# A change to a kernel

A Trainium2 kernel in Tile. Each change is traced through the code before it is run; then its result is given, and at the end why.

## The inputs

From the reference program:

~~~python
D_MODEL = 2048
BATCH = 1
SEQ = 1024
DEPTH = 1
DEC_BATCH = 8
DEC_SEQ = 16
PAST_LEN = 1024
CHUNK = 64
Q_BLOCK = 128
D_MIX = D_MODEL
D_POOL = D_MIX // 2
POOL_WINDOWS = (2, 4, 8, 16)
N_POOL_GROUPS = len(POOL_WINDOWS)
POOL_GROUP = D_POOL // N_POOL_GROUPS
POOL_HIST = max(POOL_WINDOWS) - 1
N_HEADS = 8
D_NOPE = 128
D_ROPE = 64
D_V = 128
D_MLA = N_HEADS * D_V
Q_RANK = D_MODEL // 4
KV_RANK = D_MODEL // 8
D_PLE = 256
ROPE_THETA = 10000.0
EPS = 1e-6
ATTN_SCALE = (D_NOPE + D_ROPE) ** -0.5
NEG_INF = -1e30
D_IN = 2 * D_POOL + Q_RANK + KV_RANK + D_ROPE + D_MLA
SPLIT_IDX = (D_POOL, 2 * D_POOL, 2 * D_POOL + Q_RANK, 2 * D_POOL + Q_RANK + KV_RANK,
             2 * D_POOL + Q_RANK + KV_RANK + D_ROPE)
kernel_name = 'hymba_pool_mla_streaming_step'
_drawn_inputs = setup_inputs
def setup_inputs(seed: int = 0) -> dict:
    key = jax.random.key(seed)
    ks = jax.random.split(key, 32)
    f32 = jnp.float32
    def nrm(k, shape, scale=1.0):
        return jax.random.normal(k, shape, f32) * scale
    def gain(k, n):
        return 1.0 + 0.1 * jax.random.normal(k, (DEPTH, n), f32)
    return {
        'x_prompt': nrm(ks[0], (BATCH, SEQ, D_MODEL)),
        'x_sample': nrm(ks[1], (DEC_BATCH, DEC_SEQ, D_MODEL)),
        'cache_ckv': nrm(ks[2], (DEPTH, DEC_BATCH, PAST_LEN, KV_RANK)),
        'cache_krope': nrm(ks[3], (DEPTH, DEC_BATCH, PAST_LEN, D_ROPE)),
        'state_pool': nrm(ks[4], (DEPTH, DEC_BATCH, POOL_HIST, D_POOL)),
        'p_prompt': nrm(ks[5], (DEPTH, BATCH, SEQ, D_PLE)),
        'p_sample': nrm(ks[6], (DEPTH, DEC_BATCH, DEC_SEQ, D_PLE)),
        'norm_g': gain(ks[7], D_MODEL),
        'w_in': nrm(ks[8], (DEPTH, D_MODEL, D_IN), D_MODEL ** -0.5),
        'q_norm_g': gain(ks[9], Q_RANK),
        'w_uq': nrm(ks[10], (DEPTH, Q_RANK, N_HEADS * (D_NOPE + D_ROPE)), Q_RANK ** -0.5),
        'kv_norm_g': gain(ks[11], KV_RANK),
        'w_ukv': nrm(ks[12], (DEPTH, KV_RANK, N_HEADS * (D_NOPE + D_V)), KV_RANK ** -0.5),
        'q_nope_g': gain(ks[13], D_NOPE),
        'q_rope_g': gain(ks[14], D_ROPE),
        'k_nope_g': gain(ks[15], D_NOPE),
        'k_rope_g': gain(ks[16], D_ROPE),
        'w_pool': nrm(ks[17], (DEPTH, N_POOL_GROUPS, POOL_GROUP, POOL_GROUP), POOL_GROUP ** -0.5),
        'pool_scale': gain(ks[18], D_POOL),
        'w_out': nrm(ks[19], (DEPTH, D_MIX, D_MODEL), D_MIX ** -0.5),
        'ple_norm_g': gain(ks[20], D_MODEL),
        'w_ple_gate': nrm(ks[21], (DEPTH, D_MODEL, D_MODEL), D_MODEL ** -0.5),
        'b_ple_gate': nrm(ks[22], (DEPTH, D_MODEL), 0.01),
        'w_ple': nrm(ks[23], (DEPTH, D_PLE, D_MODEL), D_PLE ** -0.5),
    }
def setup_inputs(seed=0):
    import zlib
    import numpy as np
    out = dict(_drawn_inputs(seed))
    spreads = {}
    factors = {'cache_ckv': 3.057,
     'cache_krope': 5.722,
     'q_norm_g': 8.0,
     'q_nope_g': 8.0,
     'q_rope_g': 8.0,
     'k_nope_g': 8.0,
     'ple_norm_g': 3.262,
     'b_ple_gate': 53.412}
    for name, (base, spread) in spreads.items():
        noise = np.random.default_rng([zlib.crc32(name.encode()), seed]).standard_normal(out[name].shape)
        drawn = base * np.exp(spread * noise) if base else spread * noise
        out[name] = __import__('jax').numpy.asarray(drawn.astype(out[name].dtype))
    for name, factor in factors.items():
        out[name] = (out[name] * factor).astype(out[name].dtype)
    return out
~~~

## The kernel

This version passes the check below. Parts that the changes do not touch are left out, as marked.

~~~python
from contextlib import ExitStack
import concourse.bass as bass
from concourse import mybir
F32 = mybir.dt.float32
F32R = mybir.dt.float32r
I32 = mybir.dt.int32
AF = mybir.ActivationFunctionType
ALU = mybir.AluOpType
AX = mybir.AxisListType
PSUM = bass.MemoryType.PSUM
DRAM = bass.MemoryType.DRAM
D = 2048
SEQ = 1024
NB = 8
NS = 16
NTOK = SEQ + NB * NS
P = 128
KT = D // P
TB = 384
NT = NTOK // TB
HIST = 15
H = 8
DN = 128
DR = 64
QR = 512
KVR = 256
EPS = 1e-6
SCALE = (DN + DR) ** -0.5
NEG = -1e30
RSQRT_SEED = 1597463007.0
WKC = 4
GAINS = (("norm_g", KT), ("ple_norm_g", KT), ("q_norm_g", 4), ("kv_norm_g", 2), ("b_ple_gate", KT), ("pool_scale", 8),
         ("q_nope_g", 1), ("k_nope_g", 1))
class K:
    def __init__(self, tc, io):
        self.tc, self.nc, self.io = tc, tc.nc, io
        self.n = 0
        self.queue = []
    def later(self, gen):
        if next(gen, self) is not self:
            self.queue.append(gen)
    def tick(self):
        self.queue = [g for g in self.queue if next(g, self) is not self]
    def name(self, s):
        self.n += 1
        return f"{s}_{self.n}"
    def t(self, pool, shape, tag, dt=F32, **kw):
        return pool.tile(shape, dt, tag=tag, name=self.name(tag), **kw)
    def split(self, hi, lo, src, scale=None, eng=None):
        nc = self.nc
        eng = eng or nc.vector
        if scale is None:
            nc.scalar.activation(hi, src, AF.Copy)
            eng.tensor_tensor(lo, src, hi, ALU.subtract)
        else:
            nc.scalar.activation(hi, src, AF.Copy, scale=scale)
            eng.scalar_tensor_tensor(lo, src, scale, hi, ALU.mult, ALU.subtract)
    def mm3(self, out, sh, sl, mh, ml, start, stop):
        mm = self.nc.tensor.matmul
        mm(out, sh, mh, start=start, stop=False)
        mm(out, sl, mh, start=False, stop=False)
        self.last = mm(out, sh, ml, start=False, stop=stop)
    def rsqrt(self, pool, y, v, tag):
        ve = self.nc.vector
        shape = list(y.shape)
        a = self.t(pool, shape, tag + "a")
        ve.tensor_scalar(y.bitcast(I32), v.bitcast(I32), -0.5, RSQRT_SEED, ALU.mult, ALU.add)
        for _ in range(3):
            ve.tensor_tensor(a[:], y, y, ALU.mult)
            ve.scalar_tensor_tensor(a[:], a[:], -0.5, v, ALU.mult, ALU.mult)
            ve.scalar_tensor_tensor(y, a[:], 1.5, y, ALU.add, ALU.mult)
    def spread(self, pool, ps, out, r):
        nc = self.nc
        n = r.shape[1]
        rb = self.t(pool, [P, n, P], "sq")
        nc.vector.tensor_copy(rb[:], r[:].unsqueeze(2).to_broadcast([P, n, P]))
        for j in range(n):
            nc.tensor.transpose(ps[:, j * P:(j + 1) * P], rb[:, j, :], self.ident[:])
        nc.scalar.activation(out[:], ps[:, :n * P], AF.Copy)
def load_w(k, wp, src, chunks=range(KT // WKC), scales=None, bufs=5):
    nc = k.nc
    out = {}
    for c in chunks:
        raw = k.t(wp, [P, WKC, P], "wraw", bufs=3)
        nc.sync.dma_start(raw[:], src[:, c * WKC:(c + 1) * WKC, :])
        hi = k.t(wp, [P, WKC, P], "wh", F32R, bufs=bufs)
        lo = k.t(wp, [P, WKC, P], "wl", F32R, bufs=bufs)
        if scales is None:
            k.split(hi[:], lo[:], raw[:])
        else:
            for j in range(WKC):
                kt = c * WKC + j
                k.split(hi[:, j, :], lo[:, j, :], raw[:, j, :], scales[:, kt:kt + 1])
        out[c] = (hi, lo)
    return out
def project(k, ps, w, xh, xl, kts=range(KT)):
    for i, kt in enumerate(kts):
        hi, lo = w[kt // WKC]
        j = kt % WKC
        k.mm3(ps, hi[:, j, :], lo[:, j, :], xh[:, i, :], xl[:, i, :], i == 0, i == len(kts) - 1)
def phase1(k, sc):
    tc, nc, io = k.tc, k.nc, k.io
    es, left = ExitStack(), ExitStack()
    ap = [left.enter_context(tc.tile_pool(name="p1a", bufs=1, reuse_waits="tile")),
          es.enter_context(tc.tile_pool(name="p1b", bufs=1, side="right", reuse_waits="tile"))]
    wp = es.enter_context(tc.tile_pool(name="p1w", bufs=1, side="right", reuse_waits="tile"))
    rp = es.enter_context(tc.tile_pool(name="p1r", bufs=1, side="right", reuse_waits="tile"))
    mp = es.enter_context(tc.tile_pool(name="p1m", bufs=1, space=PSUM, reuse_waits="tile"))
    xh, xl = zip(*[[k.t(ap[t > 0], [P, KT, TB], f"A{t}{x}", F32R) for x in "hl"] for t in range(NT)])
    R = [k.t(rp, [P, TB], f"R{t}") for t in range(NT)]
    def mm_bank():
        return k.t(mp, [P, 512], "mm", bufs=4)
    def aux_bank():
        return k.t(mp, [P, 512], "aux", bufs=2)
    cts = [("ckv", 20), ("ckv", 21), ("kr", 0)] + [("cq", 16 + i) for i in range(4)]
    cts += [("gp", 8 + i) for i in range(8)] + [("u", i) for i in range(8)]
    def weights(kind, ct):
        if kind != "kr":
            return load_w(k, wp, io["w_in"][ct])
        out = []
        for c in range(KT // WKC):
            raw = k.t(wp, [P, WKC, DR], "wraw", bufs=3)
            nc.sync.dma_start(raw[:], io["w_kr"][:, c * WKC:(c + 1) * WKC, :])
            hl = k.t(wp, [P, WKC, P], "wh", F32R, bufs=5)
            k.split(hl[:, :, :DR], hl[:, :, DR:], raw[:])
            out.append(hl)
        return out
    k.ones = k.t(k.cp, [P, P], "ones")
    nc.vector.memset(k.ones[:], 1.0)
    nc.scalar.activation(k.ones[:], k.ones[:], AF.Copy)
    w0 = {}
    with tc.tile_pool(name="p1x", bufs=1, side="right", reuse_waits="tile") as xp:
        for t in range(NT):
            for a, b in ([(0, 1), (1, 2)] if t == 0 else [(0, 2)]) + [(j, j + 2) for j in range(2, KT, 2)]:
                raw = k.t(xp, [P, 2, TB], "xraw", bufs=4)
                nc.sync.dma_start(raw[:, :b - a, :], io["xT"][t][:, a:b, :])
                if t == 0 and a % WKC == 0:
                    w0.update(load_w(k, wp, io["w_in"][cts[0][1]], [a // WKC]))
                if t == 0 and a == 0:
                    consts(k)
                for i in range(a, b):
                    k.split(xh[t][:, i, :], xl[t][:, i, :], raw[:, i - a, :], k.norm_g[:, i:i + 1])
    nc.sync.dma_start(k.ident[:], io["ident"])
    stats = [(k.t(rp, [P, 3, 4], f"part{t}"), k.t(rp, [P, 3], f"ssq{t}"), k.t(rp, [P, 3], f"inv{t}")) for t in range(NT)]
    def row_factor(xp, t, j):
        part, v, r = stats[t]
        for i in range(4):
            raw = k.t(xp, [P, D // 4], "xnat", bufs=3)
            nc.scalar.dma_start(raw[:], io["xN"][3 * t + j][:, i * D // 4:(i + 1) * D // 4])
            nc.scalar.activation(raw[:], raw[:], AF.Square, accum_out=part[:, j, i:i + 1])
        if j == 2:
            nc.vector.tensor_reduce(v[:], part[:], AX.X, ALU.add)
            nc.vector.tensor_scalar(v[:], v[:], 1.0 / D, EPS, ALU.mult, ALU.add)
            k.rsqrt(xp, r[:], v[:], "rs")
            yield
            yield
            yield
            k.spread(xp, aux_bank(), R[t], r)
    def latent_factor(lp, kind, t, acc):
        yield
        yield
        a = aux_bank()
        for j in range(3):
            nc.tensor.matmul(a[:, j:j + 1], acc[:, j * P:(j + 1) * P], k.ones[:, :1], start=True, stop=True)
        r = stats[t][2]
        v = k.t(lp, [P, 3], "lv")
        s = k.t(lp, [P, 3], "ls")
        nc.vector.tensor_tensor(v[:], r[:], r[:], ALU.mult)
        nc.vector.scalar_tensor_tensor(v[:], a[:, :3], 1.0 / (KVR if kind == "ckv" else QR), v[:], ALU.mult, ALU.mult)
        nc.vector.tensor_scalar_add(v[:], v[:], EPS)
        k.rsqrt(lp, s[:], v[:], "lrs")
        nc.vector.tensor_tensor(s[:], s[:], r[:], ALU.mult)
        yield
        yield
        out = k.t(lp, [P, TB], "srow")
        k.spread(lp, aux_bank(), out, s)
        nc.sync.dma_start(sc["s_" + kind][t][:], out[:])
    def gated(pool, kind, n, t, w):
        ps = mm_bank()
        project(k, ps[:, :TB], w, xh[t], xl[t])
        k.tick()
        ev = k.t(pool, [P, TB], "ev", bufs=3)
        nc.vector.tensor_tensor(ev[:], ps[:, :TB], R[t][:], ALU.mult)
        nc.scalar.activation(ev[:], ev[:], AF.Silu)
        nc.sync.dma_start(sc[kind][t][:, n, :], ev[:])
    with tc.tile_pool(name="p1c", bufs=1, side="right", reuse_waits="tile") as lp:
        kc = k.t(lp, [P, 9, DR], "kc")
        ks = k.t(lp, [P, 9, DR], "ks")
        rope_tables(k, lp, kc, ks, io["k_rope_g2"], 1.0)
        acc = {}
        for i, (kind, ct) in enumerate(cts[:7]):
            w, wn = (w0 if i == 0 else wn), weights(*cts[i + 1])
            for t in range(NT):
                ps = mm_bank()
                if kind == "kr":
                    for kt in range(KT):
                        st = w[kt // WKC][:, kt % WKC, :]
                        nc.tensor.matmul(ps[:, :TB], st, xh[t][:, kt, :], start=kt == 0, stop=False)
                        nc.tensor.matmul(ps[:, :TB], st, xl[t][:, kt, :], start=False, stop=kt == KT - 1)
                    k.tick()
                    k.later(rope_key(k, lp, aux_bank, ps, R[t], kc, ks, t, sc))
                    continue
                project(k, ps[:, :TB], w, xh[t], xl[t])
                k.tick()
                for j in range(6 * i + 2 * t, min(6 * i + 2 * t + 2, 9)):
                    k.later(row_factor(lp, *divmod(j, 3)))
                first = ct in (20, 16)
                last = ct in (21, 19)
                n = ct - (20 if kind == "ckv" else 16)
                ev = k.t(lp, [P, TB], "ev", bufs=3)
                nc.scalar.activation(ev[:], ps[:, :TB], AF.Copy)
                nc.sync.dma_start(sc[kind][t][:, n, :], ev[:])
                if first:
                    acc[t] = k.t(lp, [P, TB], f"acc{t}")
                    nc.vector.tensor_tensor(acc[t][:], ev[:], ev[:], ALU.mult)
                else:
                    sq = k.t(lp, [P, TB], "sq")
                    nc.vector.tensor_tensor(sq[:], ev[:], ev[:], ALU.mult)
                    nc.vector.tensor_tensor(acc[t][:], acc[t][:], sq[:], ALU.add)
                if last:
                    k.later(latent_factor(lp, kind, t, acc[t]))
        for i in range(2):
            w, wn = wn, weights(*cts[8 + i])
            for t in range(NT):
                gated(lp, "gp", i, t, w)
    with tc.tile_pool(name="p1p", bufs=1, side="right", reuse_waits="tile") as pp:
        inv = k.t(pp, [P, 16], "inv")
        nc.sync.dma_start(inv[:], io["inv_cnt"])
        pool = Pool(k, pp, aux_bank, inv, sc)
        late = None
        for i, (kind, ct) in enumerate(cts[9:]):
            w, wn = wn, weights(*(cts[10 + i] if 10 + i < len(cts) else ("gm", 22)))
            for t in range(NT):
                if kind == "gp":
                    gated(pp, kind, ct - 8, t, w)
                    continue
                ps = mm_bank()
# ... lines 238 to 243 left out
                pool.tile(ct, t, ps, R[t])
# ... lines 245 to 250 left out
    gp = es.enter_context(tc.tile_pool(name="p1g", bufs=1, side="right", reuse_waits="tile"))
    for i in range(1, 8):
        w, wn = wn, weights("gm", 23 + i) if i < 7 else None
        for t in range(NT):
            gated(gp, "gm", i, t, w)
            if i == 7 and t == 0:
                left.close()
                yield
    es.close()
    yield
def rope_tables(k, pool, tcos, tsin, gain2, scale):
    nc, io = k.nc, k.io
    g = k.t(pool, [P, 2, DR], "ropeg")
    nc.sync.dma_start(g[:], gain2.partition_broadcast(P))
    nc.sync.dma_start(tcos[:], io["rope_cos"])
    nc.sync.dma_start(tsin[:], io["rope_sin"])
    for tab, i in ((tcos, 0), (tsin, 1)):
        gb = g[:, i:i + 1, :].to_broadcast([P, 9, DR])
        nc.vector.scalar_tensor_tensor(tab[:], tab[:], float(scale), gb, ALU.mult, ALU.mult)
def rotate(k, out, xn, tmp, c, s, eng):
    h = DR // 2
    eng.tensor_tensor(tmp[..., :h], xn[..., h:], s[..., :h], ALU.mult)
    eng.tensor_tensor(tmp[..., h:], xn[..., :h], s[..., h:], ALU.mult)
    eng.tensor_tensor(xn, xn, c, ALU.mult)
    eng.tensor_tensor(out, xn, tmp, ALU.add)
def rope_key(k, lp, aux_bank, ps, R, kc, ks, t, sc):
    nc = k.nc
    x = k.t(lp, [P, TB], "ev", bufs=3)
    nc.vector.tensor_tensor(x[:], ps[:, :TB], R[:], ALU.mult)
    yield
    a = aux_bank()
    av = a[:, :TB].rearrange("p (j c) -> p j c", j=3)
# ... lines 283 to 300 left out
    nc.sync.dma_start(k.io["krope"][:, sl, :], o[:, :, 0, :])
    yield
    yield
    b = aux_bank()
    for j in range(3):
# ... lines 306 to 309 left out
class Pool:
    def __init__(self, k, pp, aux_bank, inv, sc):
        self.k, self.pp, self.aux, self.inv, self.sc = k, pp, aux_bank, inv, sc
        self.d = {}
        self.prev = None
    def weights(self, g):
        k, pp = self.k, self.pp
        raw = k.t(pp, [P, 2, 256], "pwraw")
        k.nc.sync.dma_start(raw[:], k.io["w_pool"][g])
        self.wh = k.t(pp, [P, 2, 256], "pwh", F32R)
        self.wl = k.t(pp, [P, 2, 256], "pwl", F32R)
        k.split(self.wh[:], self.wl[:], raw[:])
    def window(self, u, n, out, w, lead=()):
        k, pp, nc = self.k, self.pp, self.k.nc
        L = n + HIST
# ... lines 325 to 338 left out
        k, pp, nc, io, sc = self.k, self.pp, self.k.nc, self.k.io, self.sc
# ... lines 340 to 366 left out
        k, pp, nc, sc = self.k, self.pp, self.k.nc, self.sc
# ... lines 368 to 383 left out
def consts(k):
    nc, io, cp = k.nc, k.io, k.cp
    n = io["gains"].shape[1]
    g = k.t(cp, [P, n], "gains")
    nc.sync.dma_start(g[:], io["gains"])
    o = 0
    for nm, w in GAINS:
        setattr(k, nm, g[:, o:o + w])
        o += w
    k.ident = k.t(cp, [P, P], "ident")
class Embed:
    def __init__(self, k, es, sc, banks, bufs=2):
        self.k, self.sc, self.banks, self.bufs = k, sc, banks, bufs
        self.at = None
        self.pl = es.enter_context(k.tc.tile_pool(name="p5a", bufs=1, side="right", reuse_waits="tile"))
        self.pp = es.enter_context(k.tc.tile_pool(name="p5p", bufs=1, space=PSUM, reuse_waits="tile"))
# ... lines 400 to 421 left out
class Shared:
    def __init__(self, k):
        self.left = ExitStack()
        pl = self.left.enter_context(k.tc.tile_pool(name="mid", bufs=1, reuse_waits="tile"))
        self.wkh = k.t(pl, [P, 2, H * DN], "wkh", F32R)
        self.wkl = k.t(pl, [P, 2, H * DN], "wkl", F32R)
    def late(self, k, es):
        pr = es.enter_context(k.tc.tile_pool(name="midr", bufs=1, side="right", reuse_waits="tile"))
        NQ = H * NS
        self.qp = k.t(pr, [P, 2, NB, NQ], "qp")
        self.qr = k.t(pr, [P, NB, NQ], "qr")
        self.lnew = k.t(pr, [P, NB, NQ], "lnew")
        self.cnw = [k.t(pr, [P, KVR + 2], f"cnw{x}", F32R) for x in "hl"]
        for tl, v in zip(self.cnw, (1.0, 0.0)):
            k.nc.scalar.activation(tl[:, KVR:], k.ones[:, :2], AF.Copy, scale=v)
def phase2(k, sc, sh, fill):
    tc, nc, io = k.tc, k.nc, k.io
    NQ = H * NS
    es = ExitStack()
    pl = es.enter_context(tc.tile_pool(name="p2a", bufs=1, reuse_waits="tile"))
    def bank(tag):
        return k.t(pp, [P, 512], tag, bufs=5 if tag == "pb" else 2)
    def raw_w(shape, src):
        raw = k.t(pl, shape, "raw", bufs=2)
        nc.sync.dma_start(raw[:], src)
        return raw
    def latent(nm, j, n, g, sfx="", bufs=2):
        t, cols = blk(j)
        pool = pl if nm == "ckv" and not sfx else pq
        raw = k.t(pool, [P, n, P], "raw" + nm + sfx, bufs=bufs if nm == "ckv" else 1)
        s = k.t(pl, [P, P], "srow", bufs=2)
        nc.sync.dma_start(raw[:], sc[nm][t][:, :, cols])
        nc.sync.dma_start(s[:], sc["s_" + nm][t][:, cols])
        for i in range(n):
            nc.vector.scalar_tensor_tensor(raw[:, i, :], raw[:, i, :], g[:, i:i + 1], s[:], ALU.mult, ALU.mult)
        hi = k.t(pool, [P, n, P], nm + "h" + sfx, F32R, bufs=bufs)
        lo = k.t(pool, [P, n, P], nm + "l" + sfx, F32R, bufs=bufs)
        k.split(hi[:], lo[:], raw[:])
        if nm == "ckv":
            nc.sync.dma_start(io["ckvT"][t][:, :, cols], raw[:])
        return hi, lo, raw
    wk = (sh.wkh, sh.wkl)
    wv = (k.t(pl, [P, 2, H * DN], "wvh", F32R), k.t(pl, [P, 2, H * DN], "wvl", F32R))
    def load_kv(c):
        sl = slice((c % 2) * 512, (c % 2 + 1) * 512)
        w = (wk, wv)[c // 2]
        k.split(w[0][:, :, sl], w[1][:, :, sl], raw_w([P, 2, 512], io["w_kv"][:, :, c * 512:(c + 1) * 512])[:])
# ... lines 469 to 490 left out
    def halves(x, r):
        for c in range(2):
            hs = slice(4 * c, 4 * c + 4)
            nc.vector.tensor_tensor(x[:, hs, :], x[:, hs, :], r[:, hs, :], ALU.mult)
# ... lines 495 to 514 left out
    def keys_out(j, kn):
        kT = k.t(pw, [P, H, P], "T", bufs=2)
        for c in range(2):
            a = bank("pt")
            for i in range(4):
                nc.tensor.transpose(a[:, i * P:(i + 1) * P], kn[:, 4 * c + i, :], k.ident[:])
            nc.scalar.activation(kT[:, 4 * c:4 * c + 4, :], a[:].rearrange("p (h d) -> p h d", h=4), AF.Copy)
        nc.sync.dma_start(sc["kT"][:, :, j * P:(j + 1) * P].rearrange("h p q -> p h q"), kT[:])
    def queries(j):
        ch, cl, _ = cq[j]
        qn = k.t(pw, [P, H, DN + DR], "qn", bufs=2)
        for g in range(4):
            ps = bank("pb")
            for rt in range(4):
                k.mm3(ps[:, :TB], ch[:, rt, :], cl[:, rt, :], wq[g][0][:, rt, :], wq[g][1][:, rt, :], rt == 0, rt == 3)
            nc.scalar.activation(qn[:, 2 * g:2 * g + 2, :], ps[:, :TB].rearrange("p (h d) -> p h d", h=2), AF.Copy)
        r, rr = inv_norms(qn[:, :, :DN], qn[:, :, DN:])
        halves(qn[:, :, :DN], r)
        qr = k.t(pw, [P, H, DR], "qr", bufs=2)
        nc.vector.tensor_tensor(qr[:], qn[:, :, DN:], rr, ALU.mult)
        tmp = k.t(pw, [P, H, DR], "qtmp")
        rotate(k, qr[:], qr[:], tmp[:], qc[:, j:j + 1, :].to_broadcast([P, H, DR]),
               qs[:, j:j + 1, :].to_broadcast([P, H, DR]), nc.vector)
        return j, qn, qr
    def queries_out(j, qn):
        pos = slice(j * P, (j + 1) * P)
        qT = k.t(pw, [P, H, P], "T", bufs=2)
        for c in range(2):
            a = bank("pt")
            for i in range(4):
                nc.tensor.transpose(a[:, i * P:(i + 1) * P], qn[:, 4 * c + i, :DN], k.ident[:])
            nc.scalar.activation(qT[:, 4 * c:4 * c + 4, :], a[:].rearrange("p (h d) -> p h d", h=4), AF.Copy, scale=gqk[:])
        if j < 8:
            nc.sync.dma_start(sc["qT"][:, :, pos].rearrange("h p q -> p h q"), qT[:])
        return qT
    def rotary_out(j, qr):
        pos = slice(j * P, (j + 1) * P)
        rT = k.t(pw, [P, 4, P], "rT")
        a = bank("pt")
        for i in range(4):
            nc.tensor.transpose(a[:, i * P:(i + 1) * P], qr[:, 2 * i:2 * i + 2, :].rearrange("p h d -> p (h d)"), k.ident[:])
        nc.vector.tensor_copy(rT[:], a[:].rearrange("p (h d) -> p h d", h=4))
        nc.sync.dma_start(sc["qrT"][:, :, pos].rearrange("(a h) p q -> (h p) a q", h=2), rT[:])
    def hl(tag, shape, src):
        hi, lo = k.t(pw, shape, tag + "h", F32R), k.t(pw, shape, tag + "l", F32R)
        k.split(hi[:], lo[:], src)
        return hi, lo
    def latent_queries(g, q):
        w = hl("sw", [P, 4, KVR], raw_w([P, 4, KVR], io["w_kT"][:, 4 * g:4 * g + 4, :])[:])
        for rt in range(2):
            ps = k.t(pp, [P, 4, P], "pb", bufs=5)
            rs = slice(rt * P, (rt + 1) * P)
            for i in range(4):
                k.mm3(ps[:, i, :], w[0][:, i, rs], w[1][:, i, rs], q[0][:, i, :], q[1][:, i, :], True, True)
            for i in range(4):
                hs = slice((4 * g + i) * NS, (4 * g + i + 1) * NS)
                nc.vector.tensor_copy(sh.qp[:, rt, :, hs], ps[:, i, :].rearrange("p (b s) -> p b s", b=NB))
    def own_keys(c8):
        ch, cl, craw = c8
        mask = k.t(pw, [P, NB], "mask")
        nc.sync.dma_start(mask[:], io["own"])
        a = bank("pt")
        for rt in range(2):
            nc.tensor.transpose(a[:, rt * P:(rt + 1) * P], craw[:, rt, :], k.ident[:])
        k.split(sh.cnw[0][:, :KVR], sh.cnw[1][:, :KVR], a[:, :KVR])
        kraw = raw_w([P, P], sc["krT2"][NT - 1][:, TB - P:])
        kst = k.t(pw, [P, P], "kst", F32R)
        nc.scalar.activation(kst[:], kraw[:], AF.Copy)
        nc.vector.tensor_tensor(kst[DR:, :], kraw[DR:, :], kst[DR:, :], ALU.subtract)
        v = k.t(pw, [P, H], "v1", bufs=2)
        r = k.t(pw, [P, H], "r1", bufs=2)
        for c in range(2):
            ps = bank("pb")
            sl = slice(c * 512, (c + 1) * 512)
            for rt in range(2):
                k.mm3(ps[:], ch[:, rt, :], cl[:, rt, :], wk[0][:, rt, sl], wk[1][:, rt, sl], rt == 0, rt == 1)
            sq = k.t(pw, [P, 4, DN], "sq")
            nc.scalar.activation(sq[:], ps[:].rearrange("p (h d) -> p h d", h=4), AF.Square)
            nc.vector.tensor_reduce(v[:, 4 * c:4 * c + 4], sq[:], AX.X, ALU.add)
        nc.vector.tensor_scalar(v[:], v[:], 1.0 / DN, EPS, ALU.mult, ALU.add)
        k.rsqrt(pw, r[:], v[:], "rs")
        for c in range(2):
            bs = slice(4 * c, 4 * c + 4)
            q = hl("sw", [P, 2, 4, NQ], sh.qp[:, :, bs, :])
            qr = hl("sq", [P, 4 * NQ], sh.qr[:, bs, :].rearrange("p b q -> p (b q)"))
            ps, ro = bank("pb"), bank("pb")
            for rt in range(2):
                k.mm3(ps[:], ch[:, rt, :], cl[:, rt, :], *[x[:, rt, :, :].rearrange("p b q -> p (b q)") for x in q],
                      rt == 0, rt == 1)
            nc.tensor.matmul(ro[:], kst[:], qr[0][:], start=True, stop=False)
            nc.tensor.matmul(ro[:], kst[:], qr[1][:], start=False, stop=True)
            for i in range(4):
                nc.vector.tensor_tensor(sh.lnew[:, 4 * c + i, :].rearrange("p (h s) -> p h s", s=NS),
                                        ps[:, i * NQ:(i + 1) * NQ].rearrange("p (h s) -> p h s", s=NS),
                                        r[:].unsqueeze(2).to_broadcast([P, H, NS]), ALU.mult)
            lv = sh.lnew[:, bs, :].rearrange("p b q -> p (b q)")
            nc.vector.tensor_tensor(lv, lv, ro[:], ALU.add)
        nc.vector.tensor_tensor(sh.lnew[:], sh.lnew[:], mask[:].unsqueeze(2).to_broadcast([P, NB, NQ]), ALU.add)
    def rotary8():
        raw = k.t(pl, [P, H, P], "raw", bufs=2)
        for i in range(2):
            nc.sync.dma_start(raw[i * DR:(i + 1) * DR], sc["qrT"][:, :, SEQ:].rearrange("h p q -> p h q"))
        for h in range(H):
            nc.gpsimd.tensor_copy(sh.qr[:, :, h * NS:(h + 1) * NS], raw[:, h, :].rearrange("p (b s) -> p b s", b=NB))
    yield
    pp = es.enter_context(tc.tile_pool(name="p2p", bufs=1, space=PSUM, reuse_waits="tile"))
    pq = es.enter_context(tc.tile_pool(name="p2c", bufs=1, reuse_waits="tile"))
    pw = es.enter_context(tc.tile_pool(name="p2b", bufs=1, reuse_waits="tile"))
    cq = {8: latent("cq", 8, 4, k.q_norm_g)}
    wq = [(k.t(pq, [P, 4, TB], f"wqh{g}", F32R), k.t(pq, [P, 4, TB], f"wql{g}", F32R)) for g in range(4)]
    for g in range(4):
        for i in range(2):
            sl = slice(2 * i, 2 * i + 2)
            k.split(wq[g][0][:, sl, :], wq[g][1][:, sl, :], raw_w([P, 2, TB], io["w_uq"][g][:, sl, :])[:])
    ckv[8] = latent("ckv", 8, 2, k.kv_norm_g, "8", 1)
    qc = k.t(pq, [P, 9, DR], "qc")
    qs = k.t(pq, [P, 9, DR], "qs")
    rope_tables(k, pq, qc, qs, io["q_rope_g2"], SCALE)
    def key_steps(j):
        kp = keys(j)
        yield
        keys_out(*kp)
    def query_steps(j):
        _, qn, qr = queries(j)
        yield
        if j != 8:
            yield
        qT = queries_out(j, qn)
        if j == 8:
            q8.extend(hl(("sq", "q8")[g], [P, 4, P], qT[:, 4 * g:4 * g + 4, :]) for g in range(2))
        yield
        yield
        rotary_out(j, qr)
        if j == 8:
            rotary8()
    def run(gen):
        k.tick()
        k.later(gen)
    q8 = []
    k.later(key_steps(0))
    run(key_steps(1))
    run(query_steps(8))
    cq[0] = latent("cq", 0, 4, k.q_norm_g)
    run(query_steps(0))
    cq[1] = latent("cq", 1, 4, k.q_norm_g)
    run(query_steps(1))
    fill()
    latent_queries(0, q8[0])
    for j in range(2, 8):
        ckv[j], cq[j] = latent("ckv", j, 2, k.kv_norm_g), latent("cq", j, 4, k.q_norm_g)
        run(key_steps(j))
        if j == 2:
            latent_queries(1, q8[1])
        if j == 4:
            own_keys(ckv[8])
        run(query_steps(j))
    yield
    while k.queue:
        k.tick()
    es.close()
    yield
def out_units(k, pl, pp, wp, sc):
    nc, io = k.nc, k.io
    mix = [(k.t(pl, [P, 8, TB], f"M{t}h", F32R), k.t(pl, [P, 8, TB], f"M{t}l", F32R)) for t in range(NT)]
    def fill(t, cs):
        for c in cs:
            raw = k.t(pl, [P, TB], "mraw", bufs=6)
            nc.sync.dma_start(raw[:], sc["mixp"][t][:, c, :])
            k.split(mix[t][0][:, c, :], mix[t][1][:, c, :], raw[:], eng=(nc.gpsimd, nc.vector)[c % 2])
    def units():
        w = load_w(k, wp, io["w_out"][0], range(2), bufs=4)
        for ct in range(KT):
            wn = load_w(k, wp, io["w_out"][ct + 1], range(2), bufs=4) if ct + 1 < KT else None
            for t in range(NT):
                ps = k.t(pp, [P, 512], "f", bufs=1)
                project(k, ps[:, :TB], w, *mix[t], range(8))
                h = k.t(pl, [P, TB], "fev", bufs=2)
                nc.sync.dma_start(h[:], io["xT"][t][:, ct, :])
                nc.vector.tensor_tensor(h[:], ps[:, :TB], h[:], ALU.add)
                nc.sync.dma_start(sc["hp"][t][:, ct, :], h[:])
                yield
            w = wn
    return fill, units()
def attend_prompt(k, sc):
    tc, nc, io = k.tc, k.nc, k.io
    es, left = ExitStack(), ExitStack()
    pl = left.enter_context(tc.tile_pool(name="p3a", bufs=1, reuse_waits="tile"))
    HW = 512
    krh = k.t(pl, [P, SEQ], "krh", F32R)
    krl = k.t(pl, [P, SEQ], "krl", F32R)
    def rope_keys():
        for t in range(NT):
            n = min(TB, SEQ - t * TB)
            raw = k.t(pl, [P, HW], "raw", bufs=4)
            nc.sync.dma_start(raw[:, :n], sc["krT2"][t][:, :n])
            sl = slice(t * TB, t * TB + n)
            k.split(krh[:, sl], krl[:, sl], raw[:, :n], eng=nc.gpsimd)
    def load(h, f):
        cols = slice(f * HW, (f + 1) * HW)
        eng = nc.gpsimd
        def pair(tag, src, shape):
            raw = k.t(pl, shape, "raw", bufs=4)
            nc.sync.dma_start(raw[:], src)
            hi = k.t(pl, shape, tag + "h", F32R, bufs=3)
            lo = k.t(pl, shape, tag + "l", F32R, bufs=3)
            k.split(hi[:], lo[:], raw[:], eng=eng)
            return hi, lo
        q = pair("q", sc["qT"][h][:, cols], [P, HW])
        kk = pair("k", sc["kT"][h][:, cols], [P, HW])
        raw = k.t(pl, [P, HW], "raw", bufs=4)
        for i in range(2):
            nc.sync.dma_start(raw[i * DR:(i + 1) * DR, :], sc["qrT"][h][:, cols])
        st = k.t(pl, [P, HW], "stk", F32R, bufs=3)
        nc.scalar.activation(st[:], raw[:], AF.Copy)
        eng.tensor_tensor(st[DR:, :], raw[DR:, :], st[DR:, :], ALU.subtract)
        v = pair("v", sc["v"][h][:, f * 4:(f + 1) * 4, :], [P, 4, DN])
        return q, kk, st, v
    class Head:
        def __init__(self, h, first):
            self.h = h
            self.parts = [first]
            self.pts = {}
            self.gate = k.t(wl, [P, SEQ], "gate")
            self.out = k.t(wl, [P, SEQ], "out")
            for t in range(NT):
                n = min(TB, SEQ - t * TB)
                nc.sync.dma_start(self.gate[:, t * TB:t * TB + n], sc["gm"][t][:, h, :n])
        def scores(self, j):
            q = slice((j % 4) * P, (j % 4 + 1) * P)
            (qh, ql), _, st, _ = self.parts[j // 4]
            nk = (j + 1) * P
            s = k.t(pp, [P, 1024], "s", bufs=2)
            for a in range(0, nk, HW):
                b = min(nk, a + HW)
                kh, kl = self.parts[a // HW][1]
                w = slice(0, b - a)
                k.mm3(s[:, a:b], qh[:, q], ql[:, q], kh[:, w], kl[:, w], True, False)
                nc.tensor.matmul(s[:, a:b], st[:, q], krh[:, a:b], start=False, stop=False)
                nc.tensor.matmul(s[:, a:b], st[:, q], krl[:, a:b], start=False, stop=True)
            nc.vector.memset(s[:DR, nk - 64:nk], NEG)
            m = k.t(pl, [P, 1], "m", bufs=2)
            sm = k.t(pl, [P, 1], "sm", bufs=2)
            nc.vector.tensor_reduce(m[:], s[:, :nk], AX.X, ALU.max, negate=True)
            e = k.t(pl, [P, SEQ], "e", bufs=2)
            nc.scalar.activation(e[:, :nk], s[:, :nk], AF.Exp, bias=m[:], accum_out=sm[:])
            nc.vector.reciprocal(sm[:], sm[:])
            nc.vector.tensor_scalar_mul(e[:, :nk], e[:, :nk], sm[:])
            return e
        def turn(self, j, e):
            qq = slice((j % 2) * P, (j % 2 + 1) * P)
            for c in range(0, j + 1, 4):
                n = min(4, j + 1 - c)
                if (j // 2, c) not in self.pts:
                    self.pts[j // 2, c] = [k.t(wl, [P, 4, 256], f"pt{x}", F32R, bufs=3) for x in "hl"]
                pth, ptl = self.pts[j // 2, c]
                tp = k.t(pp, [P, 4, P], "t", bufs=2)
                for x in range(n):
                    nc.tensor.transpose(tp[:, x, :], e[:, (c + x) * P:(c + x + 1) * P], k.ident[:])
                nc.scalar.activation(pth[:, :n, qq], tp[:, :n, :], AF.Copy)
                nc.vector.tensor_tensor(ptl[:, :n, qq], tp[:, :n, :], pth[:, :n, qq], ALU.subtract)
        def values(self, i):
            o = k.t(pp, [P, 256], "o", bufs=1)
            last = 2 * i + 1
            for kt in range(last + 1):
                vh, vl = self.parts[kt // 4][3]
                pth, ptl = self.pts[i, kt // 4 * 4]
                qq = slice(P if kt == last else 0, 256)
                x = kt % 4
                k.mm3(o[:, qq], vh[:, x, :], vl[:, x, :], pth[:, x, qq], ptl[:, x, qq], kt == 0, kt == last)
            w = slice(i * 256, (i + 1) * 256)
            nc.vector.tensor_tensor(self.out[:, w], o[:], self.gate[:, w], ALU.mult)
            if i == 3:
                for t in range(NT):
                    n = min(TB, SEQ - t * TB)
                    nc.sync.dma_start(sc["mixm"][t][:, self.h, :n], self.out[:, t * TB:t * TB + n])
    part = load(0, 0)
    rope_keys()
    yield
    wp = es.enter_context(tc.tile_pool(name="w", bufs=1, side="right", reuse_waits="tile"))
    fs = ExitStack()
    fp = fs.enter_context(tc.tile_pool(name="p3f", bufs=1, side="right", reuse_waits="tile"))
    pp = fs.enter_context(tc.tile_pool(name="p3p", bufs=1, space=PSUM, reuse_waits="tile"))
    wl = left.enter_context(tc.tile_pool(name="p3b", bufs=1, reuse_waits="tile"))
    fill, units = out_units(k, fp, pp, wp, sc)
    late = None
    for h in range(H):
        hd = Head(h, part)
        for j in range(8):
            e = hd.scores(j)
            if h == 0 and j < 6:
                fill(j // 2, range(j % 2 * 4, j % 2 * 4 + 4))
            if late:
                late[0].values(late[1])
                late = None
            if j == 0:
                hd.parts.append(load(h, 1))
            if j == 4 and h + 1 < H:
                part = load(h + 1, 0)
            if j > (2 if h == 0 else 3 if h == H - 1 else 1):
                next(units, None)
            hd.turn(j, e)
            if j % 2:
                late = hd, j // 2
    late[0].values(late[1])
    left.close()
    yield wp
    for _ in units:
        pass
    fs.close()
    yield
    es.close()
    yield
def blk(j):
    t, o = divmod(j, TB // P)
    return t, slice(o * P, (o + 1) * P)
def attend_samples(k, sc, sh, between, fill):
    tc, nc, io = k.tc, k.nc, k.io
    es = ExitStack()
    bp = es.enter_context(tc.tile_pool(name="p4w", bufs=1, side="right", reuse_waits="tile"))
    kp = tc.tile_pool(name="p4k", bufs=1, reuse_waits="tile")
    kb = kp.__enter__()
    pp = es.enter_context(tc.tile_pool(name="p4p", bufs=1, space=PSUM, reuse_waits="tile"))
    NQ = H * NS
    NK = 9
    HK = 4
    KW = 448
    wkh, wkl, qp, qr, lnew, cnw = sh.wkh, sh.wkl, sh.qp, sh.qr, sh.lnew, sh.cnw
    def heads(a):
        return a.rearrange("p (h s) -> p h s", s=NS)
    def queries(b):
        m = m3[b % 2]
        k.split(m[0][:, :, P:], m[1][:, :, P:], qp[:, :, b, :])
        qhl = k.t(kb, [P, 2 * NQ], "qhl", F32R, bufs=2)
        k.split(qhl[:, :NQ], qhl[:, NQ:], qr[:, b, :])
        return m, qhl
    def keys(b, f):
        cols = slice(f * HK * P, (f + 1) * HK * P)
        raw = k.t(kb, [P, 2, HK * P], "raw", bufs=2)
        nc.sync.dma_start(raw[:], io["cache_T"][b][:, :, cols])
        ch = k.t(kb, [P, 2, HK * P], "ch", F32R, bufs=3)
        cl = k.t(kb, [P, 2, HK * P], "cl", F32R, bufs=3)
        k.split(ch[:], cl[:], raw[:], eng=nc.gpsimd if b + f else nc.vector)
        kraw = k.t(kb, [P, HK * P], "kraw", bufs=2)
        for i in range(2):
            nc.sync.dma_start(kraw[i * DR:(i + 1) * DR, :], io["cache_krT"][b][:, cols])
        ks = k.t(kb, [P, HK * P], "ks", F32R, bufs=2)
        nc.scalar.activation(ks[:], kraw[:], AF.Copy)
        nc.vector.tensor_tensor(ks[DR:, :], kraw[DR:, :], ks[DR:, :], ALU.subtract)
        return ch, cl, ks
    def scores(b, f, l, q, ch, cl, ks):
        m, qhl = q
        v = k.t(kb, [P, HK, H], "v", bufs=2)
        ls = k.t(bp, [P, HK, 3 * NQ], "ls", bufs=2)
        for j in range(HK):
            c = slice(j * P, (j + 1) * P)
            ps = k.t(pp, [P, 3, 512], "k", bufs=2)
            for g in range(3):
                n = KW if g < 2 else P + NQ
                for rt in range(2):
                    if g < 2:
                        mh, ml = wkh[:, rt, g * KW:(g + 1) * KW], wkl[:, rt, g * KW:(g + 1) * KW]
                    else:
                        mh, ml = m[0][:, rt, :], m[1][:, rt, :]
                    k.mm3(ps[:, g, :n], ch[:, rt, c], cl[:, rt, c], mh, ml, rt == 0, rt == 1)
            sh.last = nc.tensor.matmul(ps[:, 2, 2 * P:], ks[:, c], qhl[:], start=True, stop=True)
            sq = k.t(kb, [P, H * DN], "sq", bufs=2)
            nc.scalar.activation(sq[:, :2 * KW].rearrange("p (g c) -> p g c", g=2), ps[:, :2, :KW], AF.Square)
            nc.scalar.activation(sq[:, 2 * KW:], ps[:, 2, :P], AF.Square)
            nc.vector.tensor_reduce(v[:, j, :], sq[:].rearrange("p (h d) -> p h d", h=H), AX.X, ALU.add)
            nc.scalar.activation(ls[:, j, :], ps[:, 2, P:], AF.Copy)
        r = k.t(kb, [P, HK, H], "r", bufs=2)
        nc.vector.tensor_scalar(v[:], v[:], 1.0 / DN, EPS, ALU.mult, ALU.add)
        k.rsqrt(kb, r[:], v[:], "rs")
        for j in range(HK):
            nc.vector.tensor_tensor(heads(l[:, f * HK + j, :]), heads(ls[:, j, :NQ]),
                                    r[:, j, :].unsqueeze(2).to_broadcast([P, H, NS]), ALU.mult)
        lv = l[:, f * HK:(f + 1) * HK, :]
        eng = nc.vector if b == NB - 1 and f else nc.gpsimd
        eng.tensor_tensor(lv, lv, ls[:, :, NQ:2 * NQ], ALU.add)
        eng.tensor_tensor(lv, lv, ls[:, :, 2 * NQ:], ALU.add)
    def weigh(b, l):
        ns = []
        for f in range(2):
            raw = k.t(bp, [P, HK, KVR], "raw", bufs=2)
            nc.sync.dma_start(raw[:], io["cache_n"][b][:, f * HK:(f + 1) * HK, :])
            n = cn[(2 * b + f) % 3]
            k.split(n[0][:, :, :KVR], n[1][:, :, :KVR], raw[:], eng=nc.gpsimd)
            ns.append(n)
        mx = k.t(bp, [P, NQ], "mx")
        nc.vector.tensor_reduce(mx[:], l[:].rearrange("p k q -> p q k"), AX.X, ALU.max)
        a = k.t(pp, [P, P], "aux")
        nc.tensor.transpose(a[:], mx[:], k.ident[:])
        m = k.t(bp, [P, 1], "m")
        nc.vector.tensor_reduce(m[:], a[:], AX.X, ALU.max)
        mb = k.t(bp, [P, P], "mb")
        nc.vector.tensor_copy(mb[:], m[:].to_broadcast([P, P]))
        a = k.t(pp, [P, 1, P], "aux")
        nc.tensor.transpose(a[:, 0, :], mb[:], k.ident[:])
        eh = k.t(bp, [P, NK, NQ], "eh", F32R)
        el = k.t(bp, [P, NK, NQ], "el", F32R)
        for c in range(0, NK, 3):
            lc = l[:, c:c + 3, :]
            nc.vector.tensor_tensor(lc, lc, a[:].to_broadcast([P, 3, NQ]), ALU.subtract)
            nc.scalar.activation(lc, lc, AF.Exp)
            k.split(eh[:, c:c + 3, :], el[:, c:c + 3, :], lc)
        o = k.t(pp, [P, KVR + 2], "aux")
        for j in range(NK):
            mh, ml = [x[:, j % HK, :] for x in ns[j // HK]] if j < 8 else [x[:] for x in cnw]
            k.mm3(o[:], eh[:, j, :], el[:, j, :], mh, ml, j == 0, j == NK - 1)
# ... lines 924 to 953 left out
    kp.__exit__(None, None, None)
    yield
    weigh(*pend)
    with tc.issue_after(sh.last.ins):
        fill(lambda: k.t(pp, [P, 3, 512], "k", bufs=2)[:, 0, :])
    gate = k.t(bp, [P, H, P], "gate")
    nc.sync.dma_start(gate[:], sc["gm"][NT - 1][:, :, TB - P:])
    for g in range(4):
        raw = k.t(bp, [P, 2, 2 * DN], "raw", bufs=2)
# ... lines 963 to 966 left out
        ps = k.t(pp, [P, 3, 512], "k", bufs=2)[:, 0, :2 * P].rearrange("p (a q) -> p a q", a=2)
# ... lines 968 to 978 left out
    es.close()
    yield
def phase5(k, sc, wp):
    tc, nc, io = k.tc, k.nc, k.io
    es = ExitStack()
    ep = es.enter_context(tc.tile_pool(name="p6e", bufs=1, reuse_waits="tile"))
    ms = ExitStack()
    mp = ms.enter_context(tc.tile_pool(name="p6m", bufs=1, reuse_waits="tile"))
    def bank():
        return k.t(pp, [P, 512], "mm", bufs=7)
    def ev():
        return k.t(ep, [P, TB], "ev", bufs=5)
    def block(pool, t, tag, n):
        return k.t(pool, [P, n, TB], f"{tag}{t}h", F32R), k.t(pool, [P, n, TB], f"{tag}{t}l", F32R)
    def fill(b, c, src):
        raw = ev()
        nc.sync.dma_start(raw[:], src)
        k.split(b[0][:, c, :], b[1][:, c, :], raw[:])
    mix = [block(mp, t, "M", KT // 2) for t in range(NT)]
    for t in range(NT):
        for c in range(KT // 2):
            fill(mix[t], c, sc["mixm"][t][:, c, :])
    yield
    pp = es.enter_context(tc.tile_pool(name="p6p", bufs=1, space=PSUM, reuse_waits="tile"))
    ap = es.enter_context(tc.tile_pool(name="p6a", bufs=1, side="right", reuse_waits="tile"))
# ... lines 1004 to 1006 left out
    def w_out(ct):
        return load_w(k, wp, io["w_out"][ct], (2, 3), bufs=4)
    def w_gate(ct):
        return load_w(k, wp, io["w_ple_gate"][ct], scales=k.ple_norm_g, bufs=4)
    w = w_out(0)
    for ct in range(KT):
# ... lines 1013 to 1032 left out
    lp = es.enter_context(tc.tile_pool(name="p6l", bufs=1, reuse_waits="tile"))
    res.append(block(lp, NT - 1, "A", KT))
    for c in range(KT):
        fill(res[-1], c, sc["h"][:, c, :])
    R = acc
    for t in range(NT):
        a = k.t(pp, [P, 512], "aux")
        for j in range(3):
            nc.tensor.matmul(a[:, j:j + 1], acc[t][:, j * P:(j + 1) * P], k.ones[:, :1], start=True, stop=True)
        v = k.t(ep, [P, 3], "v", bufs=2)
        r = k.t(ep, [P, 3], "r", bufs=2)
# ... lines 1044 to 1062 left out
    es.close()
    yield
def scratch(dp, k):
    sc = {}
    for n, w in (("ckv", 2), ("cq", 4), ("gp", 8), ("gm", 8), ("mixp", 8), ("mixm", 8), ("hp", KT), ("ple", KT)):
        sc[n] = [k.t(dp, [P, w, TB], f"{n}{t}") for t in range(NT)]
    for n in ("s_ckv", "s_cq", "krT2"):
        sc[n] = [k.t(dp, [P, TB], f"{n}{t}") for t in range(NT)]
    sc["h"] = k.t(dp, [P, KT, TB], "h2")
    sc["kT"] = k.t(dp, [H, DN, SEQ], "kT")
    sc["v"] = k.t(dp, [H, P, 8, DN], "v")
    sc["qT"] = k.t(dp, [H, DN, SEQ], "qT")
    sc["qrT"] = k.t(dp, [H, DR, NTOK], "qrT")
    return sc
def layer(tc, io):
    k = K(tc, io)
    with tc.tile_pool(name="dram", bufs=1, space=DRAM) as dp, tc.tile_pool(name="const", bufs=1) as cp:
        sc = scratch(dp, k)
# ... lines 1081 to 1084 left out
        with ExitStack() as es:
# ... lines 1086 to 1093 left out
            def between(b):
                if b == 0:
                    embed.block(1, range(8, 16))
# ... lines 1097 to 1101 left out
            next(samples)
        wp = next(prompt)
        last = phase5(k, sc, wp)
        next(last)
        next(prompt)
        next(last)
        next(prompt)
def layouts(np, i):
# ... lines 1110 to 1119 left out
    def tiles(a):
        r, n = a.shape
        return c(a.reshape(r // P, P, n // P, P).transpose(2, 1, 0, 3))
    def cols(a):
        return c(a.reshape(-1, P).T)
# ... lines 1125 to 1142 left out
    pos = np.concatenate([np.arange(SEQ), np.tile(np.arange(1024, 1024 + NS), NB)]).astype(np.float32)
# ... lines 1144 to 1148 left out
    o["inv_cnt"] = np.tile(np.float32(1) / np.arange(1, 17, dtype=np.float32), (P, 1))
# ... lines 1150 to 1152 left out
_OUTS = {"yT": (KT, P, NT, TB), "ckvT": (NT, P, 2, TB), "krope": (P, 9, DR), "npool": (8, P, 9, HIST)}
def results(np, r):
    c = np.ascontiguousarray
    y = r["yT"].transpose(2, 3, 0, 1).reshape(NTOK, D)
    ckv = r["ckvT"].transpose(0, 3, 2, 1).reshape(NTOK, KVR)
    kr = r["krope"].transpose(1, 0, 2).reshape(NTOK, DR)
    pool = r["npool"].transpose(2, 3, 0, 1).reshape(9, HIST, 8 * P)
    return (c(y[:SEQ].reshape(1, SEQ, D)), c(y[SEQ:].reshape(NB, NS, D)),
            c(ckv[:SEQ].reshape(1, 1, SEQ, KVR)), c(kr[:SEQ].reshape(1, 1, SEQ, DR)), c(pool[:1].reshape(1, 1, HIST, 8 * P)),
            c(ckv[SEQ:].reshape(1, NB, NS, KVR)), c(kr[SEQ:].reshape(1, NB, NS, DR)),
            c(pool[1:].reshape(1, NB, HIST, 8 * P)))
def kernel(**inputs):
# ... lines 1165 to 1168 left out
    arrays = layouts(np, {n: np.asarray(a) for n, a in inputs.items()})
    nc = bacc.Bacc("TRN2", target_bir_lowering=False, num_devices=1)
    io = {n: nc.dram_tensor(n, a.shape, F32, kind="ExternalInput").ap() for n, a in arrays.items()}
    for n, s in _OUTS.items():
        io[n] = nc.dram_tensor(n, s, F32, kind="ExternalOutput").ap()
    with tile.TileContext(nc, schedule_with_timeline_sim=True) as tc:
        layer(tc, io)
    r = run_bass_kernel_spmd(nc, [arrays], core_ids=[0])
    return results(np, r.results[0])
~~~

## The check

Each version is built for the chip and then run in the instruction-level simulator with its race detector on. The run must end, and the outputs must be finite and agree with the reference within bounds. A version can fail by a data race, a semaphore race, a deadlock, NaN or inf, wrong values, a read of memory that it has not written, or a refusal by the build. The simulator fills memory that was never written with NaN and refuses most reads of bytes that still belong to an earlier tile. Tile gives a tile its slot at its first write; tiles of one tag take their slots in the order in which the code first writes them, while other ready work may be reordered; a deadlock over slots is found when the kernel is built.

## Change 1, to the kernel above

~~~diff
--- before.py
+++ after.py
@@ -132,7 +132,7 @@
     with tc.tile_pool(name="p1x", bufs=1, side="right", reuse_waits="tile") as xp:
         for t in range(NT):
             for a, b in ([(0, 1), (1, 2)] if t == 0 else [(0, 2)]) + [(j, j + 2) for j in range(2, KT, 2)]:
-                raw = k.t(xp, [P, 2, TB], "xraw", bufs=4)
+                raw = k.t(xp, [P, 2, TB], "xraw", bufs=8)
                 nc.sync.dma_start(raw[:, :b - a, :], io["xT"][t][:, a:b, :])
                 if t == 0 and a % WKC == 0:
                     w0.update(load_w(k, wp, io["w_in"][cts[0][1]], [a // WKC]))
@@ -637,8 +637,7 @@
     def query_steps(j):
         _, qn, qr = queries(j)
         yield
-        if j != 8:
-            yield
+        yield
         qT = queries_out(j, qn)
         if j == 8:
             q8.extend(hl(("sq", "q8")[g], [P, 4, P], qT[:, 4 * g:4 * g + 4, :]) for g in range(2))
@@ -659,12 +658,11 @@
     cq[1] = latent("cq", 1, 4, k.q_norm_g)
     run(query_steps(1))
     fill()
-    latent_queries(0, q8[0])
     for j in range(2, 8):
         ckv[j], cq[j] = latent("ckv", j, 2, k.kv_norm_g), latent("cq", j, 4, k.q_norm_g)
         run(key_steps(j))
-        if j == 2:
-            latent_queries(1, q8[1])
+        if j < 4:
+            latent_queries(j - 2, q8[j - 2])
         if j == 4:
             own_keys(ckv[8])
         run(query_steps(j))
@@ -681,12 +679,13 @@
             raw = k.t(pl, [P, TB], "mraw", bufs=6)
             nc.sync.dma_start(raw[:], sc["mixp"][t][:, c, :])
             k.split(mix[t][0][:, c, :], mix[t][1][:, c, :], raw[:], eng=(nc.gpsimd, nc.vector)[c % 2])
+    state = {"last": False}
     def units():
         w = load_w(k, wp, io["w_out"][0], range(2), bufs=4)
         for ct in range(KT):
             wn = load_w(k, wp, io["w_out"][ct + 1], range(2), bufs=4) if ct + 1 < KT else None
             for t in range(NT):
-                ps = k.t(pp, [P, 512], "f", bufs=1)
+                ps = k.t(pp, [P, 1024], "s", bufs=2) if state["last"] else k.t(pp, [P, 512], "f")
                 project(k, ps[:, :TB], w, *mix[t], range(8))
                 h = k.t(pl, [P, TB], "fev", bufs=2)
                 nc.sync.dma_start(h[:], io["xT"][t][:, ct, :])
@@ -694,7 +693,7 @@
                 nc.sync.dma_start(sc["hp"][t][:, ct, :], h[:])
                 yield
             w = wn
-    return fill, units()
+    return fill, units(), state
 def attend_prompt(k, sc):
     tc, nc, io = k.tc, k.nc, k.io
     es, left = ExitStack(), ExitStack()
@@ -795,7 +794,7 @@
     fp = fs.enter_context(tc.tile_pool(name="p3f", bufs=1, side="right", reuse_waits="tile"))
     pp = fs.enter_context(tc.tile_pool(name="p3p", bufs=1, space=PSUM, reuse_waits="tile"))
     wl = left.enter_context(tc.tile_pool(name="p3b", bufs=1, reuse_waits="tile"))
-    fill, units = out_units(k, fp, pp, wp, sc)
+    fill, units, state = out_units(k, fp, pp, wp, sc)
     late = None
     for h in range(H):
         hd = Head(h, part)
@@ -810,7 +809,7 @@
                 hd.parts.append(load(h, 1))
             if j == 4 and h + 1 < H:
                 part = load(h + 1, 0)
-            if j > (2 if h == 0 else 3 if h == H - 1 else 1):
+            if j > (2 if h == 0 else 4 if h == H - 1 else 1):
                 next(units, None)
             hd.turn(j, e)
             if j % 2:
@@ -818,6 +817,7 @@
     late[0].values(late[1])
     left.close()
     yield wp
+    state["last"] = True
     for _ in units:
         pass
     fs.close()
~~~

### Trace

1. The hunks, in order.
   - `xraw` in `p1x` goes from 4 to 8 buffers of `[P, 2, TB]`.
   - `query_steps`: the second `yield` is now taken for j = 8 as well, so `queries_out(8)`, the `q8` tiles, `rotary_out(8)` and `rotary8()` each come one tick later.
   - `latent_queries(0, q8[0])` moves from after `fill()` into the loop at j = 2; `latent_queries(1, q8[1])` moves from j = 2 to j = 3.
   - `out_units`: a dict `state`. The PSUM tile is tag "f" without `bufs=`, or tag "s" `[P, 1024]`, `bufs=2`, once `state["last"]` is true. The return value has three parts.
   - `attend_prompt`: unpacks three values, the threshold for the last head goes from 3 to 4, and `state["last"] = True` is set after `yield wp`.

2. Space for `xraw`. One buffer is 2·384·4 = 3072 B per partition, so 8 take 24576 B. Beside it stand A0 to A2, 6·24576 = 147456; `p1w`, 6144 + 10240 + 10240 = 26624; `p1r`, 3·1536 plus small statistics, about 4992; and constants 512 + 256 + 512 = 1280. The sum is about 204928 B against 212992 (the Trainium skill's SBUF page gives about 208 KiB usable).
   Could something unseen also be open, such as `mid` at 16384 B? `p1c` later takes the same place, above the same pools. It holds `kc`, `ks` 4608, `ropeg` 512, `xnat` 6144, `ev` 4608, `sq` 1536, `acc` 4608 and `srow` 1536, which is 23552. `rope_key`'s `o`, indexed as `[:, :, 0, :]` on a DR-wide row, adds at least 3·64·4 = 768, and the small `lv`, `ls`, `rsa`, `lrsa` add at least 4·32. That gives at least 24448, some 128 B short of 24576 before the remaining `rope_key` tiles in left-out lines. The printed total leaves about 8 KiB.

3. `xraw` data. For t = 0, a = 0, b = 1 the DMA writes `raw[:, :1, :]` and the split reads `raw[:, 0, :]`. For a = 2 both halves are written and read. The buffer count does not alter which bytes are read, and a ninth tile takes a slot only after a release.

4. Is `q8[0]` filled before it is indexed? Numbering the ticks: T1 is `run(key_steps(1))`, T2 `run(query_steps(8))`, T3 query 0, T4 query 1, T5 key 2, T6 query 2, T7 key 3.
   Query 8 runs `queries(8)` after T2 and stops at its first yield. T3 moves it to the second, and T4 runs `queries_out(8)` and `q8.extend(...)`. T5 passes a yield; T6 runs `rotary_out(8)` and `rotary8()`.
   `latent_queries(0, q8[0])` is called after T5, and `latent_queries(1, q8[1])` after T7. The list has had both entries since T4, and `extend` consumes its generator at once. No index error.

5. Do the `q8` tiles keep their bytes? They have tags "sqh"/"sql" and "q8h"/"q8l", one buffer each. The next printed users of "sqh" are in `own_keys` at j = 4, after both calls. `inv_norms`, `keys` and `block` are left out, so their tags cannot be seen. Tile would also hold the slot until the last reader.

6. `own_keys` at j = 4 reads `sh.qp` and `sh.qr`. `qp` rows for heads 0 to 3 come from j = 2 and heads 4 to 7 from j = 3, each for rt 0 and 1: the full 128 columns per sample. `qr` is written by `rotary8` at T6, eight heads. All writers precede the reader in code. `rotary8` reads `sc["qrT"][:, :, SEQ:]`, which `rotary_out(8)` writes on the line before; Tile tracks that dependence.

7. Slots under the extra delay, first "qn", `bufs=2`. Order 8, 0, 1, 2. `qn(1)` needs `qn(8)` free; its last reader is `queries_out(8)` in T4, before `queries(1)`, which follows that tick. `qn(2)`, after T6, needs `queries_out(0)`, which is T5. This closes in code order.

8. "qr", `bufs=2`: `qr(1)` after T4 needs `qr(8)`, whose last reader `rotary_out(8)` is now at T6 instead of T5. So the first write of `qr(1)` must wait for work later in the code. Can that later work depend on it?
   `rotary_out(8)` needs `qr(8)`, the first `rT`, and a "pt" bank in tag order. Nearest ahead of it in "pt" are `queries_out(8)` (T4) and `queries_out(0)` (T5). Those need `qn(8)`, `qn(0)` and "T" tiles, none derived from `qr(1)`. In T6 the queue is [8, 0, 1, key 2], so `rotary_out(8)` takes its bank before `queries_out(1)` and `keys_out(2)`.
   Ready work may pass a write that lacks a slot, so the transposes run and free `qr(8)`. The old schedule had the same inversion with T5.

9. What newly stands between is `queries_out(0)`, `keys(2)` and `latent_queries(0)`. The last uses "pb", "sw" and "raw", none needed by `rotary_out(8)`. `keys(2)` is left out, so whether it draws a "pt" bank cannot be seen; a cycle would further need that bank's drain to wait on a tile of `queries(1)`. The printed lines show no such edge.

10. "raw", `bufs=2`: the order is `latent_queries(0)`, then `rotary8` after T6's rotary output, then `latent_queries(1)`. The first frees its slot after the split into "sw". `rotary8`'s DMA waits on `rotary_out(8)`, which needs no "raw". No ring appears.

11. PSUM in `p3p`. "s" is 4096 B, two banks, twice: 4. "t" takes 2, "o" 1, "f" 1 by the pool's `bufs=1`: 8 banks. The late branch uses tag "s" with the same shape and count, so nothing grows. Its matmul writes `ps[:, :384]`, 1536 B, inside the first bank, and the add reads exactly those columns. The first matmul has start set and clears its bank's bits, as the PSUM page of the Trainium skill describes, so old score sums cannot remain.

12. Unit counts. Head 0 gives j = 3..7, 5; heads 1 to 6 give 6 each, 36; head 7 gives j = 5..7, 3. That is 44 of 48, so four remain: ct = 14 t = 2, and ct = 15 t = 0..2. Weights for ct = 15 were issued at the start of ct = 14, and at ct = 15 `wn` is None. The remaining units use `fp`, `pp` and `wp`, all open until `fs.close()`; `left.close()` frees none of them. `phase5`'s early part reads only `mixm`, so the later `hp` write is not missed.

13. `state` is read when each unit is resumed, so the flag set after `yield wp` covers exactly those four. The "s" slots are released by the last scores' Exp readers, all issued earlier.

14. Weighing: the riskiest change is the longer hold of `qr(8)` against `qr(1)`. It closes by queue order in T6 and by "pt" users ahead of it that do not need `qr(1)`. The remaining doubt is the hidden body of `keys` and the phase 1 space margin. The forecast is that the version passes.

Verdict before the run: it passes the check (chance of passing: 88 in 100).

### Result

The version passed the check.

## Why change 1 passed

A near version read memory that it had not written, or went out of bounds:

~~~text
RuntimeError: Attempt to read data for sbuf tensor M2h_2114_12944 (id: 1673) accessed memory that's potentially conflicting with
  - wvh_2095_12867 (line 48, 
~~~

From that version to this one:

~~~diff
--- before.py
+++ after.py
@@ -133,5 +133,5 @@
         for t in range(NT):
             for a, b in ([(0, 1), (1, 2)] if t == 0 else [(0, 2)]) + [(j, j + 2) for j in range(2, KT, 2)]:
-                raw = k.t(xp, [P, 2, TB], "xraw", bufs=4)
+                raw = k.t(xp, [P, 2, TB], "xraw", bufs=8)
                 nc.sync.dma_start(raw[:, :b - a, :], io["xT"][t][:, a:b, :])
                 if t == 0 and a % WKC == 0:
@@ -638,6 +638,5 @@
         _, qn, qr = queries(j)
         yield
-        if j != 8:
-            yield
+        yield
         qT = queries_out(j, qn)
         if j == 8:
@@ -660,10 +659,9 @@
     run(query_steps(1))
     fill()
-    latent_queries(0, q8[0])
     for j in range(2, 8):
         ckv[j], cq[j] = latent("ckv", j, 2, k.kv_norm_g), latent("cq", j, 4, k.q_norm_g)
         run(key_steps(j))
-        if j == 2:
-            latent_queries(1, q8[1])
+        if j < 4:
+            latent_queries(j - 2, q8[j - 2])
         if j == 4:
             own_keys(ckv[8])
@@ -812,5 +810,5 @@
             if j == 4 and h + 1 < H:
                 part = load(h + 1, 0)
-            if j > (1 if h == 0 else 4 if h >= H - 2 else 1):
+            if j > (2 if h == 0 else 4 if h == H - 1 else 1):
                 next(units, None)
             hd.turn(j, e)
~~~

The easiest break is in head 0 of `attend_prompt`, where the mix blocks are filled while units already read them. `fill(j // 2, range(j % 2 * 4, j % 2 * 4 + 4))` writes `M0` at j = 0 and 1, `M1` at 2 and 3, `M2` at 4 and 5. Each unit runs `project(k, ps[:, :TB], w, *mix[t], range(8))`, so it reads all eight chunks.

With `2 if h == 0` the first three units come at j = 3, 4 and 5. The third reads `M2` after the j = 5 fill, which stands above `next(units, None)` in the body. There is no trip to spare.

The near version had `1 if h == 0`, so its units came at j = 2, 3 and 4. The third read `M2h` with only chunks 0 to 3 written; chunks 4 to 7 were filled one trip later. That matches the message: reading `M2h` met bytes of `wvh`, a tile of an earlier pool. The chunk is not named, so chunks 4 to 7 are likely rather than stated.

The rule comes from the code and the check's terms: Tile orders a read after writes that precede it in the code, and cannot supply a write that comes later. The change keeps the 2 and alters only the last head's threshold, 3 to 4, on the same line.

On a chip. No chip run of this version is shown, and a pass in the simulator leaves that open.

The trace in hindsight. The forecast was right, though the most fragile place was not tested. Step 12 counts "Head 0 gives j = 3..7, 5", but never sets those trips against `fill`, which completes `M2` only at j = 5. Step 14 instead calls the hold of `qr(8)` against `qr(1)` the riskiest change.

The recounts hold: 5 + 36 + 3 = 44 of 48 units, 204928 B in phase 1, `rotary_out(8)` at T6, and eight PSUM banks. One detail of step 9 is false: `latent_queries(0)` does not newly stand between `qr(1)` and `rotary_out(8)`. In the old code it came after `fill()` and before the tick that ran `rotary_out(8)`, so it already stood there; only `queries_out(0)` and `keys(2)` are new. The conclusion does not depend on it.

Steps 5 and 9 leaned partly on left-out bodies, `keys` above all, and step 2 on an incomplete view of open pools. The pass settles that the build finds no slot deadlock there and that the space fits.

To carry over. When a threshold decides at which trip interleaved work starts, list trip by trip which chunks each fill has written and which the consumer reads, down to the order of the two calls within one trip.
